# A change to a kernel

A Trainium2 kernel in raw Bass. Each change is traced through the code before it is run; then its result is given, and at the end why.

## The inputs

From the reference program:

~~~python
D_MODEL = 1024
BATCH = 1
SEQ = 1024
DEPTH = 2
PLE_DIM = 256
RET_HEADS = 6
RET_HEAD_DIM = 64
RET_WIDTH = RET_HEADS * RET_HEAD_DIM
POOL_WINDOWS = (2, 4, 8, 16)
POOL_GROUPS = len(POOL_WINDOWS)
POOL_GROUP_DIM = 64
POOL_WIDTH = POOL_GROUPS * POOL_GROUP_DIM
MLSTM_HEADS = 4
MLSTM_HEAD_DIM = 96
MLSTM_WIDTH = MLSTM_HEADS * MLSTM_HEAD_DIM
MLSTM_CONV = 4
MIX_WIDTH = RET_WIDTH + POOL_WIDTH + MLSTM_WIDTH
IN_WIDTH = 4 * RET_WIDTH + POOL_WIDTH + 4 * MLSTM_WIDTH + 2 * MLSTM_HEADS
CHUNK = 128
D_FF = -(-8 * D_MODEL // (3 * 256)) * 256
ROPE_BASE = 10000.0
EPS = 1e-6
kernel_name = "hybrid_retention_pool_mlstm_block"
_drawn_inputs = setup_inputs
def setup_inputs(seed: int = 0) -> dict:
    key = jax.random.key(seed)
    ks = jax.random.split(key, 24)
    f32 = jnp.float32
    def nrm(k, shape, scale):
        return jax.random.normal(k, shape, f32) * scale
    def gain(k, shape):
        return 1.0 + 0.05 * jax.random.normal(k, shape, f32)
    return {
        "x": nrm(ks[0], (BATCH, SEQ, D_MODEL), 1.0),
        "p": nrm(ks[1], (DEPTH, BATCH, SEQ, PLE_DIM), 1.0),
        "positions": jnp.broadcast_to(jnp.arange(SEQ, dtype=jnp.int32), (BATCH, SEQ)),
        "norm_mix": gain(ks[2], (DEPTH, D_MODEL)),
        "w_in": nrm(ks[3], (DEPTH, D_MODEL, IN_WIDTH), D_MODEL ** -0.5),
        "ret_gn": gain(ks[4], (DEPTH, RET_WIDTH)),
        "pool_w": nrm(ks[5], (DEPTH, POOL_GROUPS, POOL_GROUP_DIM, POOL_GROUP_DIM), POOL_GROUP_DIM ** -0.5),
        "pool_scale": gain(ks[6], (DEPTH, POOL_WIDTH)),
        "conv_w": nrm(ks[7], (DEPTH, MLSTM_CONV, 2 * MLSTM_WIDTH), MLSTM_CONV ** -0.5),
        "conv_b": nrm(ks[8], (DEPTH, 2 * MLSTM_WIDTH), 0.02),
        "b_igate": nrm(ks[9], (DEPTH, MLSTM_HEADS), 0.1),
        "b_fgate": jnp.broadcast_to(jnp.linspace(3.0, 6.0, MLSTM_HEADS, dtype=f32), (DEPTH, MLSTM_HEADS)) + nrm(ks[10], (DEPTH, MLSTM_HEADS), 0.1),
        "mlstm_gn": gain(ks[11], (DEPTH, MLSTM_WIDTH)),
        "w_out": nrm(ks[12], (DEPTH, MIX_WIDTH, D_MODEL), MIX_WIDTH ** -0.5),
        "norm_ffn": gain(ks[13], (DEPTH, D_MODEL)),
        "w_gate_up": nrm(ks[14], (DEPTH, D_MODEL, 2 * D_FF), D_MODEL ** -0.5),
        "w_down": nrm(ks[15], (DEPTH, D_FF, D_MODEL), D_FF ** -0.5),
        "norm_ple": gain(ks[16], (DEPTH, D_MODEL)),
        "w_ple_gate": nrm(ks[17], (DEPTH, D_MODEL, D_MODEL), D_MODEL ** -0.5),
        "w_ple_proj": nrm(ks[18], (DEPTH, PLE_DIM, D_MODEL), PLE_DIM ** -0.5),
        "norm_final": gain(ks[19], (D_MODEL,)),
    }
def setup_inputs(seed=0):
    import zlib
    import numpy as np
    out = dict(_drawn_inputs(seed))
    spreads = {}
    factors = {'conv_b': 4.099,
     'b_igate': 200.0,
     'mlstm_gn': 2.725,
     'norm_ple': 5.67,
     'ret_gn': 3.118,
     'pool_scale': 2.94}
    for name, (base, spread) in spreads.items():
        noise = np.random.default_rng([zlib.crc32(name.encode()), seed]).standard_normal(out[name].shape)
        drawn = base * np.exp(spread * noise) if base else spread * noise
        out[name] = __import__('jax').numpy.asarray(drawn.astype(out[name].dtype))
    for name, factor in factors.items():
        out[name] = (out[name] * factor).astype(out[name].dtype)
    return out
~~~

## The kernel

This version passes the check below. Parts that the changes do not touch are left out, as marked.

~~~python
from contextlib import ExitStack
import numpy as np
import concourse.bass as bass
from concourse import mybir
F32 = mybir.dt.float32
F32R = mybir.dt.float32r
I32 = mybir.dt.int32
ACT = mybir.ActivationFunctionType
ALU = mybir.AluOpType
AX = mybir.AxisListType
P = 128
D = 1024
S = 1024
HALF = 512
# ... lines 15 to 18 left out
RW = RH * RD
PAIRS = RW // P
PW = 256
MH, MD = 4, 96
MW = MH * MD
MC = MW // P
CONV = 4
CHUNK = 128
NCH = S // CHUNK
# ... lines 28 to 33 left out
NBS = FT - NSTD
PARTS = [range(0, 8), range(8, 14), range(14, 22)]
U_GATES, U_MQ, U_MK, U_MV, U_MO, U_RG, U_POOL, U_RET, U_OUT, U_FFN = 0, 1, 4, 7, 10, 13, 16, 18, 27, 35
U_DN = U_FFN + 2 * NSTD
U_PROJ = U_DN + 8 * len(PARTS)
U_GATE = U_PROJ + 2
UNITS = U_GATE + 8
RING = 3
# ... lines 42 to 60 stand in the diff
A_CB = A_CW + 6 * CONV
A_GB = A_CB + 6
A_RG = A_GB + 1
A_PS = A_RG + PAIRS
A_MG = A_PS + 2
A_PW = A_MG + MC
# ... lines 67 to 97 left out
    return P * len(PARTS[part_of(u)[0]]) if U_DN <= u < U_PROJ else 1024
FILL0 = [sum(unit_fills(v) for v in range(u)) for u in range(UNITS + 1)]
# ... lines 100 to 108 stand in the diff
    "turn": lambda p: [(("kz", p, 0), 0), (("kz", p, 1), 1), (("vt", p, 0), 2), (("vt", p, 1), 3)],
    "scores": lambda p: [(("rs", p, e, h), 2 * e + h) for h in range(2) for e in range(2)],
# ... lines 111 to 117 left out
def plan_aux():
    table, order, per_bank = {}, 0, [0] * 4
    for item in MACRO:
# ... lines 121 to 126 left out
        for name, bank in fills:
            table[name] = (bank, order, per_bank[bank])
            order += 1
# ... lines 130 to 136 stand in the diff
def plan_weights():
    loads, occupant, took, raw_before = [], [None] * 6, {}, {}
    at, unit_turn, block_turn, last_in = 0, 0, 0, [None] * 4
# ... lines 140 to 146 left out
    for L in range(DEPTH):
# ... lines 148 to 165 left out
ROW_OF = {key: t for t, (key, _) in enumerate(LOADS)}
def ring_slot(L, u):
    return TOOK[("unit", L, u)][0]
class Signal:
    def __init__(self, sem, per_layer, start=0):
        self.sem, self.per_layer, self.start = sem, per_layer, start
    def at(self, layer, k):
# ... lines 173 to 178 stand in the diff
        def sb(name, shape, dt=F32):
            return ctx.enter_context(nc.sbuf_tensor(name, shape, dt))[:]
        def sem(name):
            return ctx.enter_context(nc.semaphore(name))
        XB = 4 * KC * S
# ... lines 184 to 186 left out
        hh_at, hl_at, x_at, mix_at, w_at = [arena_at + i * XB for i in range(5)]
# ... lines 188 to 190 left out
        const = sb("const", [P, C_ALL])
# ... lines 192 to 197 left out
        rows = sb("rows", [P, 2, S])
        small = sb("small", [P, 64])
        zero1 = sb("zero1", [P, 1])
        def at(name, offset, shape, dt=F32):
            return nc.alloc_sbuf_tensor_at(name, shape, dt, offset=offset)[:]
        hh = at("h_hi", hh_at, [P, KC, S], F32R)
        hl = at("h_lo", hl_at, [P, KC, S], F32R)
        hl_whole = at("h_whole", hl_at, [P, KC, S])
        x = at("x", x_at, [P, KC, S])
# ... lines 207 to 228 stand in the diff
        rw = [at(f"ret_t{i}", w_at + gw * i, [P, S]) for i in range(7)]
        keep_w = at("ffn_bw", w_at, [P, 2, 4, HALF], F32R)
        keep_b_whole = at("ffn_b_whole", mix_at, [P, 4, 4, HALF])
        keep_w_whole = at("ffn_bw_whole", w_at, [P, 2, 4, HALF])
        plo_whole = at("p_whole", w_at + 8192, [P, 2, S])
        sqr = at("squares", w_at + 16384, [P, 2, HALF])
        sg = at("silu_g", w_at + 16384, [P, 2, HALF])
        acc = at("square_sum", w_at + 20480, [P, 2, HALF])
        act_t = at("act", w_at + 20480, [P, 2, 2, HALF])
        diag = at("diag", w_at + 24576, [P, 2, 4, P])
        s_one = at("w_sum", w_at + 28672, [P, HALF])
        phi = at("p_hi", w_at, [P, 2, S], F32R)
# ... lines 241 to 248 stand in the diff
        ones = const[:, C_ONE:C_ONE + P]
        eps_c, one_c = small[:, 0:1], small[:, 1:2]
        mprev = small[0:MH, 8:8 + NCH]
        rt_c, rc_c = small[:, 16:24], small[:, 24:32]
        den_c, mean_c = small[:, 32:36], small[:, 40:44]
        stat = sb("stat", [P, NCH, MH])
# ... lines 255 to 267 left out
        aux_done = Signal(sem("aux_done"), AUX_FILLS)
        aux_emptied = [Signal(sem(f"aux_emptied{b}"), AUX_PER_BANK[b], 1) for b in range(4)]
# ... lines 270 to 288 left out
        act_hi_made = Signal(sem("act_hi_made"), FT)
        act_ready = Signal(sem("act_ready"), FT)
# ... lines 291 to 297 stand in the diff
        rc_sig = Signal(sem("token_rstd"), 6)
        ml_rt = Signal(sem("ml_root"), 1)
        ret_rstd = Signal(sem("ret_rstd"), 2 * PAIRS)
        ret_sq = Signal(sem("ret_squares"), 2 * PAIRS)
# ... lines 302 to 307 left out
        vec_step = Signal(sem("vec_step"), VEC_STEPS)
# ... lines 309 to 326 left out
        def aux_at(L, name):
            return aux_done.at(L, AUX[name][1] + 1)
        def aux_read(name):
            return aux_emptied[AUX[name][0]].sem
        def aux_read_at(L, name):
            return aux_emptied[AUX[name][0]].at(L, AUX[name][2] + 1)
        def aux_free_at(L, name):
            return aux_emptied[AUX[name][0]].at(L, AUX[name][2])
        def mark_at(L, name):
            return vec_step.at(L, marks[name])
        def pbank(u, k):
            return proj[:, (FILL0[u] + k) % 4, :]
        def abank(name):
            return aux[:, AUX[name][0], :]
# ... lines 341 to 373 left out
        def banks_of(b):
            group = proj if (NBS - 1 - b) % 2 else aux
            first = (FILL0[U_DN] - 4) % 4 if group is proj else 0
# ... lines 377 to 382 stand in the diff
            return a11, a12, a11, s_one, a21, a12, a22
        def operand_slot(L, b, i):
            at6 = TOOK[("block", L, b, i)][0]
            o = slice(HALF * (at6 % 2), HALF * (at6 % 2) + HALF)
# ... lines 387 to 392 left out
        def _(v):
            steps = [0]
            def count(mark=None):
                steps[0] += 1
                if mark is not None:
                    marks[mark] = steps[0]
            def step_at(L, mark=None):
                count(mark)
                return vec_step.at(L, steps[0])
            def norm_rows(L, i, halves_of=(0, 1)):
                for h in halves_of:
                    v.wait_ge(aux_read(("sum", i, h)), aux_read_at(L, ("sum", i, h)))
# ... lines 405 to 458 left out
            def angles(turn):
# ... lines 460 to 469 left out
                to, quarter_turn = ((1, 0.0), (2, 0.25))[turn]
# ... lines 471 to 477 left out
            def evacuate(L, u, k):
                v.wait_ge(filled(u, k), filled_at(L, u, k))
                src, scale, sl = pbank(u, k), rstd[:, k, :], hs(k)
                if u == U_GATES:
                    src, scale, dst = src[0:64], scale[0:64], mix[0:64, 0, sl]
                elif u < U_MV:
                    dst = convraw[:, (u - U_MQ) % 2, CONV - 1 + HALF * k:CONV - 1 + HALF * k + HALF]
                elif u < U_MO:
                    j = u - U_MV
                    dst = vm[:, 4 * k:4 * k + 4, P * j:P * j + P]
                    src = src.rearrange("p (n c) -> p n c", c=P)
                    scale = scale.rearrange("p (n c) -> p n c", c=P)
                elif u < U_RG:
                    dst = mix[:, 5 + u - U_MO, sl]
                elif u < U_POOL:
                    dst = mix[:, u - U_RG, sl]
                elif u < U_RET:
                    dst = mix[:, 3 + u - U_POOL, sl]
                else:
                    p, w = divmod(u - U_RET, 3)
                    dst = rqkv[:, p % 2, w, sl]
                v.tensor_tensor(dst, src, scale, ALU.mult).then_inc(emptied[bank(u, k)].sem, 1)
            def conv(L, c):
                u = U_MQ + c
                if c == 0 and L > 0:
# ... lines 503 to 509 stand in the diff
                for t in (2, 1, 0):
                    v.scalar_tensor_tensor(dst, r[:, t:t + S], w[t], dst, ALU.mult, ALU.add).then_inc(vec_step.sem, 1)
                    v.wait_ge(vec_step.sem, step_at(L, ("conv", c) if t == 0 else None))
            def running(L, src, bufs, op):
                for i in range(7):
                    sh, dst = 1 << i, bufs[i % 2]
                    a = src.rearrange("p (n c) -> p n c", c=CHUNK)
                    o = dst.rearrange("p (n c) -> p n c", c=CHUNK)
# ... lines 518 to 526 left out
            def gate_rows_1(L):
                v.wait_ge(emptied[bank(U_GATES, 0)].sem, emptied_at(L, U_GATES, 0))
                v.wait_ge(emptied[bank(U_GATES, 1)].sem, emptied_at(L, U_GATES, 1))
                v.tensor_scalar(m_[1][R4], m_[0][32:32 + MH], par[32:32 + MH, A_GB:A_GB + 1], None, ALU.add).then_inc(vec_step.sem, 1)
# ... lines 531 to 538 left out
            def gate_rows_3(L):
                u, bc = rows[R4, 0, :], m_[3][R4]
                v.scalar_tensor_tensor(u, m_[0][R4], par[R4, A_GB:A_GB + 1], bc, ALU.add, ALU.subtract).then_inc(vec_step.sem, 1)
                v.wait_ge(vec_step.sem, step_at(L))
                running(L, u, [m_[4][R4], m_[2][R4]], ALU.max)
            def gate_rows_4(L):
                u, bc, cm = rows[R4, 0, :], m_[3][R4], m_[4][R4]
                bc3, cm3 = bc.rearrange(by_chunk, c=CHUNK), cm.rearrange(by_chunk, c=CHUNK)
                for n in range(NCH - 1):
                    v.scalar_tensor_tensor(mprev[:, n + 1:n + 2], mprev[:, n:n + 1], cm3[:, n, CHUNK - 1:],
                                           bc3[:, n, CHUNK - 1:], ALU.max, ALU.add).then_inc(vec_step.sem, 1)
                    v.wait_ge(vec_step.sem, step_at(L))
                mp = mprev.unsqueeze(2).to_broadcast([MH, NCH, CHUNK])
                big = m_[2][R4].rearrange(by_chunk, c=CHUNK)
# ... lines 553 to 559 stand in the diff
                v.wait_ge(vec_step.sem, step_at(L, "m_row"))
                v.tensor_tensor(m_[3][R4].rearrange(by_chunk, c=CHUNK), u.rearrange(by_chunk, c=CHUNK),
                                big[:, :, CHUNK - 1:].to_broadcast([MH, NCH, CHUNK]), ALU.subtract).then_inc(vec_step.sem, 1)
                v.wait_ge(vec_step.sem, step_at(L, "pw_log"))
            def gate_rows_5(L):
                v.wait_ge(row_act.sem, row_act.at(L, 3))
                v.tensor_scalar(rows[64:64 + MH, 0, :], m_[0][R4], MSCALE, None, ALU.mult).then_inc(vec_step.sem, 1)
                v.wait_ge(vec_step.sem, step_at(L))
# ... lines 568 to 620 stand in the diff
                                       dmat.rearrange("p h c -> p (h c)"), ALU.mult,
                                       ALU.mult).then_inc(aux_emptied[3].sem, 1)
            def ml_b(L, n):
                E = MD + 1
                v.wait_ge(aux_done.sem, aux_at(L, ("int", n)))
                v.tensor_tensor(tnum[:, :, :], abank(("int", n))[:, 0:MH * E].rearrange("p (h e) -> p h e", h=MH),
                                tt[:, n, 2, :].unsqueeze(2).to_broadcast([P, MH, E]),
                                ALU.mult).then_inc(aux_emptied[1].sem, 1)
                v.wait_ge(aux_read(("int", n)), aux_read_at(L, ("int", n)))
# ... lines 630 to 646 stand in the diff
                v.wait_ge(vec_step.sem, step_at(L))
                v.tensor_tensor(den_c, den_c, tt[:, n, 3, :], ALU.max).then_inc(vec_step.sem, 1)
# ... lines 649 to 652 left out
                v.tensor_tensor(hx, num[:, :, 0:MD], den_c.unsqueeze(2).to_broadcast([P, MH, MD]),
                                ALU.mult).then_inc(vec_step.sem, 1)
                v.wait_ge(vec_step.sem, step_at(L))
                v.tensor_reduce(mean_c, hx, AX.X, ALU.add).then_inc(vec_step.sem, 1)
                v.wait_ge(vec_step.sem, step_at(L))
                v.tensor_scalar(mean_c, mean_c, -1.0 / MD, None, ALU.mult).then_inc(vec_step.sem, 1)
                v.wait_ge(vec_step.sem, step_at(L))
                v.tensor_tensor(hx, hx, mean_c.unsqueeze(2).to_broadcast([P, MH, MD]), ALU.add).then_inc(vec_step.sem, 1)
                v.wait_ge(vec_step.sem, step_at(L))
                v.tensor_tensor(tnum[:, :, 0:MD], hx, hx, ALU.mult).then_inc(vec_step.sem, 1)
                v.wait_ge(vec_step.sem, step_at(L))
                v.tensor_reduce(stat[:, n, :], tnum[:, :, 0:MD], AX.X, ALU.add).then_inc(vec_step.sem, 1)
# ... lines 665 to 738 left out
            def turn(L, p):
                for h in range(2):
# ... lines 741 to 743 left out
                    dst = KZ[:, hs(h)].rearrange("p (n e d) -> p n e d", n=4, e=2)
# ... lines 745 to 752 left out
            def scores(L, p):
# ... lines 754 to 757 left out
                for h in range(2):
                    for e in range(2):
                        dst = SC0.rearrange("p (n c) -> p n c", c=P) if e == 0 else sc1[:, :, :]
# ... lines 761 to 1044 left out
        def _(a):
# ... lines 1046 to 1086 left out
            def load_pair(L, q, i):
                f = PARTS[q][2 * i]
                to = pair_place(i + 4 if q == 1 else i)[2]
# ... lines 1090 to 1102 left out
            def ffn_blocks(L):
                for b in range(NBS):
                    x_bank, z_bank, y_bank = banks_of(b)
                    last = b == NBS - 1
# ... lines 1107 to 1169 left out
            for c in range(KC):
                a.wait_ge(x_landed[c], 16)
                a.activation(hh[:, c, :], x[:, c, :], ACT.Copy, scale=mix_gain[:, c:c + 1]).then_inc(first_hi, 1)
# ... lines 1173 to 1175 left out
            for L in range(DEPTH):
# ... lines 1177 to 1181 left out
                for item in MACRO:
                    what, args = item[0], item[1:]
                    if what == "norm":
# ... lines 1185 to 1191 left out
                        if L == 0:
                            a.wait_ge(unit_done.sem, unit_done.at(L, 2))
                            for h in range(2):
                                a.dma_start(posi[64 * h:64 * h + 64, :],
# ... lines 1196 to 1201 stand in the diff
                            a.wait_ge(row_act.sem, row_act.at(L, 1))
# ... lines 1203 to 1208 stand in the diff
                            a.activation(rows[96:96 + MH, 0, :], mix[0:MH, 4, :], ACT.Exp,
                                         scale=-1.0).then_inc(row_act.sem, 1)
# ... lines 1211 to 1219 stand in the diff
                                    r = slice(64 * h, 64 * h + 64)
                                    a.activation(table[r, hs(h)], ang[r, 1 + i, :], ACT.Sin).then_inc(pre_act, 1)
                            for i, table in enumerate((sinT, cosT) if L == 0 else ()):
# ... lines 1223 to 1226 left out
                    elif what == "ml_cols":
                        for b in range(4):
                            a.wait_ge(aux_done.sem, aux_at(L, ("tt", b)))
# ... lines 1230 to 1238 stand in the diff
                        if n == 0:
# ... lines 1240 to 1248 stand in the diff
                            a.dma_start(turns_d, turns[:, :, :]).then_inc(turns_kept, 16)
                        for i, c in enumerate((5, 6, 7, 0, 1, 2)):
# ... lines 1251 to 1253 left out
                            a.activation(mix[:, c, :], mix[:, c, :], ACT.Sigmoid if i < 3 else ACT.Silu).then_inc(gated.sem, 1)
                        a.wait_ge(vec_step.sem, mark_at(L, ("ml_var", NCH - 1)))
                        a.activation(stat[:, :, :], stat[:, :, :], ACT.Sqrt, bias=eps_c,
                                     scale=1.0 / MD).then_inc(ml_rt.sem, 1)
                    elif what == "pool":
                        for j in range(2):
                            for h in range(2):
                                name = ("pm", j, h)
                                a.wait_ge(aux_done.sem, aux_at(L, name))
                                a.activation(mix[:, 3 + j, hs(h)], abank(name), ACT.Copy,
                                             scale=par[:, A_PS + j:A_PS + j + 1]).then_inc(aux_read(name), 1)
                    elif what == "turn":
                        p = args[0]
                        for h in range(2):
                            name = ("vt", p, h)
                            a.wait_ge(aux_done.sem, aux_at(L, name))
                            a.activation(VT[:, hs(h)], abank(name), ACT.Copy).then_inc(aux_read(name), 1)
                        if p == PAIRS - 1:
                            a.wait_ge(vec_step.sem, mark_at(L, ("cos_part", p, 0)))
# ... lines 1273 to 1370 left out
        def _(sp):
# ... lines 1372 to 1383 left out
        def _(g):
# ... lines 1385 to 1416 left out
            def block_operands(L, b):
                a11, a12, _, s1, a21, _, a22 = block_weights(L, b)
# ... lines 1419 to 1441 left out
        def _(pe):
# ... lines 1443 to 1449 left out
            def product(out, u, slot_w, col, ks, rhi, rlo, ready=None):
                last = None
                for i, (k, wk) in enumerate(ks):
                    if ready is not None:
                        ready(i, k)
                    last = three_passes(out, slot_w, wk + col, rhi(k), rlo(k), i == 0, i == len(ks) - 1)
# ... lines 1456 to 1585 left out
            for L in range(DEPTH):
                for item in MACRO:
# ... lines 1588 to 1601 left out
                    elif what == "ml_cols":
                        pe.wait_ge(vec_step.sem, mark_at(L, "rows_end"))
                        pe.wait_ge(row_act.sem, row_act.at(L, 5))
                        for b in range(4):
                            pe.wait_ge(aux_read(("tt", b)), aux_free_at(L, ("tt", b)))
                            for n in (2 * b, 2 * b + 1):
                                for s in range(2):
# ... lines 1609 to 1648 stand in the diff
                        cs, E = slice(P * n, P * n + P), MD + 1
                        pe.wait_ge(aux_read(("ms", n)), aux_read_at(L, ("ms", n)))
                        pe.wait_ge(aux_read(("tv", n)), aux_read_at(L, ("tv", n)))
                        pe.wait_ge(aux_read(("num", n)), aux_free_at(L, ("num", n)))
                        for h in range(MH):
                            ins = pe.matmul(abank(("num", n))[:, E * h:E * h + E], smat[:, h, :], vx[:, n % 2, h, :],
# ... lines 1655 to 1680 stand in the diff
                                name = ("yt", j, h)
                                pe.wait_ge(vec_step.sem, mark_at(L, ("ml_y", 4 * h + 3)))
                                pe.wait_ge(aux_read(name), aux_free_at(L, name))
                                for n in range(4):
                                    ins = pe.transpose(abank(name)[:, P * n:P * n + P], vm[:, 4 * h + n, P * j:P * j + P], ident)
                                ins.then_inc(aux_done.sem, 1)
                    elif what == "pool":
                        for j in range(2):
                            pe.wait_ge(vec_step.sem, mark_at(L, ("pooled", j)))
                            for h in range(2):
                                name = ("pm", j, h)
                                pe.wait_ge(aux_read(name), aux_free_at(L, name))
                                pe.matmul(abank(name), par[:, A_PW + P * j:A_PW + P * j + P],
                                                   mix[:, 3 + j, hs(h)], start=True, stop=True).then_inc(aux_done.sem, 1)
                    elif what == "rope":
                        p = args[0]
                        for w, nm in ((1, "pk"), (0, "pq")):
                            for h in range(2):
                                pe.wait_ge(emptied[bank(U_RET + 3 * p + w, h)].sem, emptied_at(L, U_RET + 3 * p + w, h))
                                pe.wait_ge(aux_read((nm, p, h)), aux_free_at(L, (nm, p, h)))
                                pe.matmul(abank((nm, p, h)), const[:, C_PERM:C_PERM + P],
                                                   rqkv[:, p % 2, w, hs(h)], start=True, stop=True).then_inc(aux_done.sem, 1)
                    elif what == "turn":
                        p = args[0]
                        for h in range(2):
                            name = ("kz", p, h)
                            pe.wait_ge(vec_step.sem, mark_at(L, ("roped", p, 1, h)))
# ... lines 1708 to 1832 left out
def constants():
# ... lines 1834 to 1847 left out
    for h in range(RH):
        rel = i[None, :] - i[:, None]
        c[:, C_DEC + P * h:C_DEC + P * h + P] = np.where(rel >= 0, RSCALE * gamma[h] ** np.maximum(rel, 0), 0.0)
        c[:, C_ZETA + h] = RSCALE * gamma[h] ** (CHUNK - 1 - i)
    for p in range(PAIRS):
# ... lines 1853 to 1867 stand in the diff
def pack_weights(w_in, w_out, w_gate_up, w_down, w_ple_gate, w_ple_proj):
# ... lines 1869 to 1872 left out
    def wide(u, w, row, col):
        out[ROW_OF[("unit", 0, u)]] = by_partition(w[row:row + 2 * P, col:col + HALF]).reshape(P, 1024)
# ... lines 1875 to 1917 left out
        after = f(norm_mix)[i + 1] if i + 1 < DEPTH else f(norm_final)
# ... lines 1919 to 1947 left out
~~~

## The check

Each version is built for the chip and then run in the instruction-level simulator with its race detector on. The run must end, and the outputs must be finite and agree with the reference within bounds. A version can fail by a data race, a semaphore race, a deadlock, NaN or inf, wrong values, a read of memory that it has not written, or a refusal by the build. The simulator fills memory that was never written with NaN and refuses most reads of bytes that still belong to an earlier tile.

## Change 1, to the kernel above

~~~diff
--- before.py
+++ after.py
@@ -42,19 +42,16 @@
 PRODUCTS = 7 * NBS
 M_A11, M_A12, M_S2, M_S1, M_S3, M_S4, M_A22 = range(7)
 BLOCKS = [(0, 0, 0, 96), (1, 0, 96, 128), (1, 1, 0, 64), (2, 1, 64, 128), (2, 2, 0, 32), (3, 2, 32, 128)]
-NB = len(BLOCKS)
 MIX_ORDER = [5, 6, 7, 3, 4, 0, 1, 2]
 EARLY = MIX_ORDER[:-1]
 C_ID, C_ONE, C_PERM, C_CEN, C_MEAN, C_NEG = [i * P for i in range(6)]
 C_DEC = 6 * P
 C_XI = C_DEC + RH * P
-C_SEL = C_XI + PAIRS * P
-C_ZETA = C_SEL + MH * P
+C_ZETA = C_XI + PAIRS * P
 C_GAM = C_ZETA + RH
 C_INVC = C_GAM + PAIRS
 C_INVW = C_INVC + 2 * 16
-C_BLK = C_INVW + 2
-C_PART = C_BLK + NB
+C_PART = C_INVW + 2
 C_ALL = C_PART + 1
 A_FFN, A_PLE, A_NEXT = 0, 8, 16
 A_CW = 24
@@ -100,9 +97,9 @@
 FILLS = FILL0[UNITS]
 FILLS_TOLD = FILLS - UNITS
 STAGE_FILLS = {
-    "ml_cols": lambda *a: [(("tt", b), b) for b in range(4)] + [(("so",), 0)],
-    "ml_a": lambda n: [(("tk", n), 0), (("tv", n), 1), (("mb", n), 2), (("ms", n), 3)],
-    "ml_b": lambda n: [(("num", n), 0), (("int", n), 1)] + ([(("kv0", n), 2), (("kv1", n), 3)] if n < NCH - 1 else []),
+    "ml_cols": lambda *a: [(("tt", b), b) for b in range(4)],
+    "ml_a": lambda n: [(("tk", n), 0), (("tv", n), 1), (("ms", n), 3)],
+    "ml_b": lambda n: [(("num", n), 0), (("int", n), 1)] + ([(("kv", n), 2)] if n < NCH - 1 else []),
     "ml_fin": lambda *a: [(("yt", j, h), (2 * j + h) % 4) for j in range(MC) for h in range(2)],
     "pool": lambda *a: [(("pm", j, h), 2 * j + h) for j in range(2) for h in range(2)],
     "rope": lambda p: [(("pk", p, 0), 0), (("pk", p, 1), 1), (("pq", p, 0), 2), (("pq", p, 1), 3)],
@@ -130,7 +127,7 @@
             per_bank[bank] += 1
     return table, order, per_bank
 AUX, AUX_FILLS, AUX_PER_BANK = plan_aux()
-VEC_STEPS = 348
+VEC_STEPS = 283
 OUT_LAST = [m for m in range(4, KC)] + [m for m in range(4)]
 FFN_PIECES = [(c, h) for c in range(KC) for h in range(2) if h == 0 or c % 2] + [(c, 1) for c in range(0, KC, 2)]
 PLE_PIECES = [(c, h) for c in range(4, KC) for h in range(2)] + [(c, h) for h in range(2) for c in range(4)]
@@ -173,6 +170,7 @@
         return layer * self.per_layer + (k + self.start)
 def build(nc, w_d, x_d, p_d, pos_d, const_d, par_d, early_d, out_d):
     spill_d = nc.dram_tensor("x_spill", (P, KC, S), F32, kind="Internal").ap()
+    rows_d = nc.dram_tensor("rows_spill", (MH, S + NCH), F32, kind="Internal").ap()
     act_d = nc.dram_tensor("act_spill", (P, FT, S), F32, kind="Internal").ap()
     turns_d = nc.dram_tensor("turns_spill", (P, 2, S), F32, kind="Internal").ap()
     with ExitStack() as ctx:
@@ -207,22 +205,22 @@
         mix = at("mix", mix_at, [P, KC, S])
         keep_b = at("ffn_b", mix_at, [P, 4, 4, HALF], F32R)
         pp = at("ple_in", mix_at, [P, KC, S])
-        qk = at("ml_qk", x_at, [P, 6, S])
+        qk = at("ml_qk", x_at, [P, 2 * MH, S])
         gw = 4 * S
         t_at = x_at + 6 * gw
-        dmat = at("ml_d", t_at, [P, MH, P])
-        smat = at("ml_s", t_at + 2048, [P, MH, P])
-        num = at("ml_num", t_at + 4096, [P, MH, MD + 1])
-        tnum = at("ml_tmp", t_at + 5664, [P, MH, MD + 1])
         pool_t = at("pool_t", t_at, [P, 2, S])
         vm = at("ml_v", w_at, [P, NCH, MW])
         convraw = at("conv_raw", w_at + 12288, [P, 2, S + CONV - 1])
-        kw = at("ml_kw", w_at + 12288, [P, NB, P])
-        cst = at("ml_c", w_at + 15360, [P, 2, NB, MD + 1])
-        tt = at("ml_cols", w_at + 20032, [P, NCH, 5, MH])
-        so6 = at("ml_so", w_at + 20672, [P, NB, NCH])
-        vx = at("ml_vx", w_at + 20864, [P, 2, MH, MD + 1])
-        km = at("ml_km", w_at + 23968, [P, 2, NB, P])
+        ctmp = at("conv_out", w_at + 20544, [P, 2, S])
+        kw = at("ml_kw", w_at + 12288, [P, MH, MD])
+        cst = at("ml_c", w_at + 13824, [P, 2, MH, MD + 1])
+        tt = at("ml_cols", w_at + 16960, [P, NCH, 5, MH])
+        so4 = at("ml_so", w_at + 17600, [P, MH, NCH])
+        vx = at("ml_vx", w_at + 17728, [P, 2, MH, MD + 1])
+        dmat = at("ml_d", w_at + 20864, [P, MH, P])
+        smat = at("ml_s", w_at + 22912, [P, MH, P])
+        num = at("ml_num", w_at + 24960, [P, MH, MD + 1])
+        tnum = at("ml_tmp", w_at + 26528, [P, MH, MD + 1])
         rqkv = at("ret_qkv", x_at, [P, 2, 3, S])
         sc1 = at("ret_s1", t_at, [P, NCH, P])
         rst = at("ret_state", t_at + gw, [P, NCH, RD])
@@ -241,8 +239,8 @@
         plo = at("p_lo", w_at + 8192, [P, 2, S], F32R)
         psg = at("ple_sig", w_at, [P, 2, HALF])
         pt = at("ple_t", w_at + 4096, [P, 2, HALF])
-        ang = at("ang", t_at, [P, 4, HALF])
-        posi = at("posi", t_at + 3 * 2048, [P, HALF], I32)
+        ang = at("ang", mix_at + 6 * 4 * S, [P, 4, HALF])
+        posi = at("posi", mix_at + 6 * 4 * S + 3 * 2048, [P, HALF], I32)
         proj = ctx.enter_context(nc.psum_tensor("proj", [P, 4, HALF], F32))
         aux = ctx.enter_context(nc.psum_tensor("aux", [P, 4, HALF], F32))
         ident = const[:, C_ID:C_ID + P]
@@ -291,7 +289,11 @@
         turns_kept, turns_back = sem("turns_kept"), sem("turns_back")
         h_hi = Signal(sem("h_hi_made"), 64)
         h_ready = Signal(sem("h_ready"), 64)
-        silu_made = Signal(sem("qk_ready"), 6)
+        silu_made = Signal(sem("qk_ready"), 2 * MH)
+        heads_moved = [Signal(sem(f"heads_moved{i}"), 96) for i in range(2)]
+        rows_kept, ends_spread = Signal(sem("rows_kept"), 32), Signal(sem("ends_spread"), 16 * MH)
+        d_rows = Signal(sem("d_rows_landed"), 16 * MH * NCH)
+        d_log = Signal(sem("d_log_made"), NCH)
         row_act = Signal(sem("row_funcs"), 5)
         d_exp = Signal(sem("d_exp"), NCH)
         gated = Signal(sem("gate_funcs"), 6)
@@ -377,6 +379,8 @@
             return [group[:, (first + k) % 4, :] for k in range(3)]
         def halves(tile):
             return tile[:, 0:HALF], tile[:, HALF:2 * HALF]
+        def moved_at(L, c):
+            return heads_moved[c % 2].at(L, 32 * (c // 2 + 1))
         raws = [raw[:, 0, :], raw[:, 1, :], cosT, sinT]
         def block_weights(L, b):
             (a11, a12), (a21, a22) = [halves(raws[LANDED[("block", L, b, tile)][0]]) for tile in range(2)]
@@ -503,7 +507,9 @@
                     v.wait_ge(spilled, L * 16)
                 v.wait_ge(emptied[bank(u, 0)].sem, emptied_at(L, u, 0))
                 v.wait_ge(emptied[bank(u, 1)].sem, emptied_at(L, u, 1))
-                r, dst = convraw[:, c % 2, :], qk[:, c, :]
+                r, dst = convraw[:, c % 2, :], ctmp[:, c % 2, :]
+                if c >= 2:
+                    v.wait_ge(heads_moved[c % 2].sem, moved_at(L, c - 2))
                 w = [par[:, A_CW + CONV * c + t:A_CW + CONV * c + t + 1] for t in range(CONV)]
                 v.tensor_scalar(dst, r[:, 3:3 + S], w[3], par[:, A_CB + c:A_CB + c + 1], ALU.mult, ALU.add).then_inc(vec_step.sem, 1)
                 v.wait_ge(vec_step.sem, step_at(L))
@@ -553,7 +559,7 @@
                 v.tensor_tensor(big, mp, cm3, ALU.max).then_inc(vec_step.sem, 1)
                 v.wait_ge(vec_step.sem, step_at(L))
                 v.tensor_scalar(rows[32:32 + MH, 0, :], m_[2][R4], -1.0, None, ALU.mult).then_inc(vec_step.sem, 1)
-                v.wait_ge(vec_step.sem, step_at(L))
+                v.wait_ge(vec_step.sem, step_at(L, "minus_big"))
                 v.tensor_tensor(m_[1][R4].rearrange(by_chunk, c=CHUNK), mp, big, ALU.subtract).then_inc(vec_step.sem, 1)
                 v.wait_ge(vec_step.sem, step_at(L, "inter_log"))
                 v.tensor_tensor(m_[4][R4], bc, m_[2][R4], ALU.add).then_inc(vec_step.sem, 1)
@@ -568,53 +574,31 @@
                 v.tensor_copy(rows[32:32 + MH, 1, 0:NCH],
                               m_[0][R4].rearrange(by_chunk, c=CHUNK)[:, :, CHUNK - 1]).then_inc(vec_step.sem, 1)
                 v.wait_ge(vec_step.sem, step_at(L, "rows_end"))
-            def key_blocks(L, n):
-                if n >= 2:
-                    v.wait_ge(aux_done.sem, aux_at(L, ("ms", n - 2)))
-                for j in range(MC):
-                    b = slice(2 * j, 2 * j + 2)
-                    v.tensor_tensor(km[:, n % 2, b, :], qk[:, 3 + j:4 + j, P * n:P * n + P].to_broadcast([P, 2, P]),
-                                    const[:, C_BLK + 2 * j:C_BLK + 2 * j + 2].unsqueeze(2).to_broadcast([P, 2, P]),
-                                    ALU.mult).then_inc(vec_step.sem, 1)
-                    count(("key_blocks", n))
             def ml_a(L, n):
                 if n == 0:
                     if L == 0:
                         v.wait_ge(pre_act, 4)
-                    v.wait_ge(silu_made.sem, silu_made.at(L, 6))
-                    key_blocks(L, 0)
-                    v.memset(kw[:, :, :], 0.0).then_inc(vec_step.sem, 1)
-                    v.wait_ge(vec_step.sem, step_at(L))
                     v.memset(cst[:, 0, :, :], 0.0).then_inc(vec_step.sem, 1)
                     v.wait_ge(vec_step.sem, step_at(L, "c_zero"))
                     v.memset(vx[:, :, :, MD:MD + 1], 1.0).then_inc(vec_step.sem, 1)
                     v.wait_ge(vec_step.sem, step_at(L, "vx_ones"))
                     for b in range(4):
                         v.wait_ge(aux_read(("tt", b)), aux_read_at(L, ("tt", b)))
-                    v.wait_ge(aux_read(("so",)), aux_read_at(L, ("so",)))
+                    v.wait_ge(ends_spread.sem, ends_spread.at(L, 16 * MH))
                 v.wait_ge(aux_done.sem, aux_at(L, ("tk", n)))
                 if n > 0:
-                    v.wait_ge(aux_done.sem, aux_at(L, ("kv1", n - 1)))
-                for b, (h, j, r0, r1) in enumerate(BLOCKS):
-                    ins = v.tensor_scalar(kw[:, b, r0:r1], abank(("tk", n))[:, P * j + r0:P * j + r1],
-                                          tt[:, n, 4, h:h + 1], None, ALU.mult)
-                    if b < NB - 1:
-                        ins.then_inc(vec_step.sem, 1)
-                        count(("kw_first", n))
-                    else:
-                        ins.then_inc(aux_emptied[0].sem, 1)
-                v.wait_ge(aux_done.sem, aux_at(L, ("mb", n)))
-                mb = abank(("mb", n)).rearrange("p (h c) -> p h c", h=MH)
-                if n < NCH - 1:
-                    key_blocks(L, n + 1)
+                    v.wait_ge(aux_done.sem, aux_at(L, ("kv", n - 1)))
+                v.tensor_tensor(kw[:, :, :], abank(("tk", n))[:, 0:MW].rearrange("p (h d) -> p h d", h=MH),
+                                tt[:, n, 4, :].unsqueeze(2).to_broadcast([P, MH, MD]), ALU.mult).then_inc(aux_emptied[0].sem, 1)
+                v.wait_ge(d_rows.sem, d_rows.at(L, 16 * MH * (n + 1)))
                 for h in range(MH):
-                    ins = v.scalar_tensor_tensor(dmat[:, h, :], mb[:, h, :], tt[:, n, 0, h:h + 1],
+                    ins = v.scalar_tensor_tensor(dmat[:, h, :], dmat[:, h, :], tt[:, n, 0, h:h + 1],
                                                  const[:, C_NEG:C_NEG + P], ALU.add, ALU.add)
                     if h < MH - 1:
                         ins.then_inc(vec_step.sem, 1)
                         count()
                     else:
-                        ins.then_inc(aux_emptied[2].sem, 1)
+                        ins.then_inc(d_log.sem, 1)
                 v.wait_ge(aux_done.sem, aux_at(L, ("ms", n)))
                 v.wait_ge(d_exp.sem, d_exp.at(L, n + 1))
                 v.scalar_tensor_tensor(smat.rearrange("p h c -> p (h c)"), abank(("ms", n)), MSCALE,
@@ -630,17 +614,14 @@
                 v.tensor_tensor(num[:, :, :], abank(("num", n))[:, 0:MH * E].rearrange("p (h e) -> p h e", h=MH),
                                 tnum[:, :, :], ALU.add).then_inc(aux_emptied[0].sem, 1)
                 if n < NCH - 1:
-                    a, b = cst[:, n % 2, :, :], cst[:, (n + 1) % 2, :, :]
+                    a, b = cst[0:MD, n % 2, :, :], cst[0:MD, (n + 1) % 2, :, :]
                     if n > 0:
-                        v.wait_ge(aux_read(("kv0", n - 1)), aux_read_at(L, ("kv0", n - 1)))
-                        v.wait_ge(aux_read(("kv1", n - 1)), aux_read_at(L, ("kv1", n - 1)))
-                    v.tensor_tensor(b, a, so6[:, :, n:n + 1].to_broadcast([P, NB, E]), ALU.mult).then_inc(vec_step.sem, 1)
+                        v.wait_ge(aux_read(("kv", n - 1)), aux_read_at(L, ("kv", n - 1)))
+                    v.tensor_tensor(b, a, so4[0:MD, :, n:n + 1].to_broadcast([MD, MH, E]), ALU.mult).then_inc(vec_step.sem, 1)
                     v.wait_ge(vec_step.sem, step_at(L))
-                    for i in range(2):
-                        v.wait_ge(aux_done.sem, aux_at(L, (f"kv{i}", n)))
-                        v.tensor_tensor(b[:, 3 * i:3 * i + 3, :], b[:, 3 * i:3 * i + 3, :],
-                                        abank((f"kv{i}", n))[:, 0:3 * E].rearrange("p (b e) -> p b e", b=3),
-                                        ALU.add).then_inc(aux_emptied[2 + i].sem, 1)
+                    v.wait_ge(aux_done.sem, aux_at(L, ("kv", n)))
+                    v.tensor_tensor(b, b, abank(("kv", n))[0:MD, 0:MH * E].rearrange("p (h e) -> p h e", h=MH),
+                                    ALU.add).then_inc(aux_emptied[2].sem, 1)
                 v.wait_ge(aux_read(("num", n)), aux_read_at(L, ("num", n)))
                 den3 = den_c.unsqueeze(2)
                 v.scalar_tensor_tensor(den3, num[:, :, MD:E], -1.0, num[:, :, MD:E], ALU.mult, ALU.max).then_inc(vec_step.sem, 1)
@@ -1196,6 +1177,14 @@
                                             pos_d[hs(h)].partition_broadcast(64)).then_inc(pos_landed, 16)
                     elif what == "unit":
                         u = args[0]
+                        if U_MQ < u <= U_MV:
+                            c = u - U_MQ - 1
+                            a.wait_ge(vec_step.sem, mark_at(L, ("conv", c)))
+                            for h, j, r0, r1 in BLOCKS:
+                                if j == c % MC:
+                                    to = P * j + r0 - MD * h
+                                    a.dma_start(qk[to:to + r1 - r0, MH * (c // MC) + h, :],
+                                                ctmp[r0:r1, c % 2, :]).then_inc(heads_moved[c % 2].sem, 16)
                         if u == U_MQ + 1:
                             a.wait_ge(vec_step.sem, mark_at(L, "neg_abs"))
                             a.activation(mix[0:MH, 3, :], mix[0:MH, 3, :], ACT.Exp).then_inc(row_act.sem, 1)
@@ -1203,6 +1192,8 @@
                             a.activation(mix[0:MH, 3, :], mix[0:MH, 3, :], ACT.Ln,
                                          bias=one_c[0:MH]).then_inc(row_act.sem, 1)
                         if u == U_MV + 1:
+                            a.wait_ge(vec_step.sem, mark_at(L, "minus_big"))
+                            a.dma_start(rows_d[:, 0:S], rows[32:32 + MH, 0, :]).then_inc(rows_kept.sem, 16)
                             a.wait_ge(vec_step.sem, mark_at(L, "inter_log"))
                             a.activation(mix[0:MH, 0, :], mix[0:MH, 1, :], ACT.Exp).then_inc(row_act.sem, 1)
                             a.wait_ge(vec_step.sem, mark_at(L, "m_row"))
@@ -1211,9 +1202,18 @@
                             a.wait_ge(vec_step.sem, mark_at(L, "pw_log"))
                             a.activation(rows[0:MH, 1, :], mix[0:MH, 3, :], ACT.Exp).then_inc(row_act.sem, 1)
                         if u == U_MV + 2:
-                            for c in range(6):
-                                a.wait_ge(vec_step.sem, mark_at(L, ("conv", c)))
-                                a.activation(qk[:, c, :], qk[:, c, :], ACT.Silu).then_inc(silu_made.sem, 1)
+                            for i in range(2 * MH):
+                                for c in range(MC * (i // MH), MC * (i // MH) + min(i % MH, MC - 1) + 1):
+                                    a.wait_ge(heads_moved[c % 2].sem, moved_at(L, c))
+                                a.activation(qk[0:MD, i, :], qk[0:MD, i, :], ACT.Silu).then_inc(silu_made.sem, 1)
+                            a.wait_ge(rows_kept.sem, rows_kept.at(L, 16))
+                            for h in range(MH):
+                                a.dma_start(dmat[:, h, :], rows_d[h, 0:P].partition_broadcast(P)).then_inc(d_rows.sem, 16)
+                            a.wait_ge(vec_step.sem, mark_at(L, "rows_end"))
+                            a.dma_start(rows_d[:, S:S + NCH], rows[32:32 + MH, 1, 0:NCH]).then_inc(rows_kept.sem, 16)
+                            a.wait_ge(rows_kept.sem, rows_kept.at(L, 32))
+                            for h in range(MH):
+                                a.dma_start(so4[:, h, :], rows_d[h, S:S + NCH].partition_broadcast(P)).then_inc(ends_spread.sem, 16)
                             for i, table in enumerate((sinT, cosT) if L == 0 else ()):
                                 a.wait_ge(trig_step, 9 + 7 * i)
                                 for h in range(2):
@@ -1230,9 +1230,6 @@
                             src = abank(("tt", b)).rearrange("p (n q h) -> p n q h", n=2, q=8)
                             a.activation(tt[:, 2 * b:2 * b + 2, :, :], src[:, :, 0:5, 0:MH],
                                          ACT.Copy).then_inc(aux_emptied[b].sem, 1)
-                        a.wait_ge(aux_done.sem, aux_at(L, ("so",)))
-                        a.activation(so6.rearrange("p b n -> p (b n)"), abank(("so",))[:, 0:NB * NCH],
-                                     ACT.Copy).then_inc(aux_emptied[0].sem, 1)
                     elif what == "ml_a":
                         n = args[0]
                         a.wait_ge(aux_done.sem, aux_at(L, ("tv", n)))
@@ -1240,9 +1237,13 @@
                             a.wait_ge(vec_step.sem, mark_at(L, "vx_ones"))
                         a.activation(vx[:, n % 2, :, 0:MD], abank(("tv", n))[:, 0:MW].rearrange("p (h d) -> p h d", h=MH),
                                      ACT.Copy).then_inc(aux_emptied[1].sem, 1)
-                        a.wait_ge(aux_read(("mb", n)), aux_read_at(L, ("mb", n)))
+                        a.wait_ge(d_log.sem, d_log.at(L, n + 1))
                         a.activation(dmat.rearrange("p h c -> p (h c)"), dmat.rearrange("p h c -> p (h c)"),
                                      ACT.Exp).then_inc(d_exp.sem, 1)
+                        if n < NCH - 1:
+                            a.wait_ge(aux_read(("ms", n)), aux_read_at(L, ("ms", n)))
+                            for h in range(MH):
+                                a.dma_start(dmat[:, h, :], rows_d[h, P * (n + 1):P * (n + 2)].partition_broadcast(P)).then_inc(d_rows.sem, 16)
                     elif what == "gate_funcs":
                         if L == 0:
                             a.wait_ge(trig_spread, 64)
@@ -1609,40 +1610,26 @@
                                     o = (n % 2) * 256 + s * P
                                     ins = pe.transpose(abank(("tt", b))[:, o:o + P], rows[:, s, P * n:P * n + P], ident)
                             ins.then_inc(aux_done.sem, 1)
-                        pe.wait_ge(aux_read(("so",)), aux_free_at(L, ("so",)))
-                        for i, (h, *_) in enumerate(BLOCKS):
-                            ins = pe.matmul(abank(("so",))[:, NCH * i:NCH * i + NCH],
-                                            const[32:32 + MH, C_SEL + P * h:C_SEL + P * h + P],
-                                            rows[32:32 + MH, 1, 0:NCH], start=True, stop=True)
-                        ins.then_inc(aux_done.sem, 1)
                     elif what == "ml_a":
                         n = args[0]
                         cs = slice(P * n, P * n + P)
                         if n == 0:
-                            pe.wait_ge(silu_made.sem, silu_made.at(L, 6))
+                            pe.wait_ge(silu_made.sem, silu_made.at(L, 2 * MH))
                             for u in range(U_MV, U_MO):
                                 pe.wait_ge(emptied[bank(u, 0)].sem, emptied_at(L, u, 0))
                                 pe.wait_ge(emptied[bank(u, 1)].sem, emptied_at(L, u, 1))
                         pe.wait_ge(aux_read(("tk", n)), aux_free_at(L, ("tk", n)))
-                        for j in range(MC):
-                            ins = pe.transpose(abank(("tk", n))[:, P * j:P * j + P], qk[:, 3 + j, cs], ident)
+                        for h in range(MH):
+                            ins = pe.transpose(abank(("tk", n))[:, MD * h:MD * h + MD], qk[0:MD, MH + h, cs], ident[0:MD, 0:MD])
                         ins.then_inc(aux_done.sem, 1)
                         pe.wait_ge(aux_read(("tv", n)), aux_free_at(L, ("tv", n)))
                         for j in range(MC):
                             ins = pe.transpose(abank(("tv", n))[:, P * j:P * j + P], vm[:, n, P * j:P * j + P], ident)
                         ins.then_inc(aux_done.sem, 1)
-                        pe.wait_ge(aux_read(("mb", n)), aux_free_at(L, ("mb", n)))
+                        pe.wait_ge(aux_read(("ms", n)), aux_free_at(L, ("ms", n)))
                         for h in range(MH):
-                            ins = pe.matmul(abank(("mb", n))[:, P * h:P * h + P],
-                                            const[32:32 + MH, C_SEL + P * h:C_SEL + P * h + P],
-                                            rows[32:32 + MH, 0, cs], start=True, stop=True)
-                        ins.then_inc(aux_done.sem, 1)
-                        pe.wait_ge(aux_read(("ms", n)), aux_free_at(L, ("ms", n)))
-                        pe.wait_ge(vec_step.sem, mark_at(L, ("key_blocks", n)))
-                        for b, (h, j, *_) in enumerate(BLOCKS):
-                            ins = pe.matmul(abank(("ms", n))[:, P * h:P * h + P], km[:, n % 2, b, :], qk[:, j, cs],
-                                            start=b == 0 or BLOCKS[b - 1][0] != h,
-                                            stop=b == NB - 1 or BLOCKS[b + 1][0] != h)
+                            ins = pe.matmul(abank(("ms", n))[:, P * h:P * h + P], qk[0:MD, MH + h, cs], qk[0:MD, h, cs],
+                                            start=True, stop=True)
                         ins.then_inc(aux_done.sem, 1)
                     elif what == "ml_b":
                         n = args[0]
@@ -1655,26 +1642,21 @@
                                             start=True, stop=True)
                         ins.then_inc(aux_done.sem, 1)
                         if n > 0:
-                            pe.wait_ge(aux_read(("kv0", n - 1)), aux_read_at(L, ("kv0", n - 1)))
-                            pe.wait_ge(aux_read(("kv1", n - 1)), aux_read_at(L, ("kv1", n - 1)))
+                            pe.wait_ge(aux_read(("kv", n - 1)), aux_read_at(L, ("kv", n - 1)))
                         else:
                             pe.wait_ge(vec_step.sem, mark_at(L, "c_zero"))
                         pe.wait_ge(aux_read(("int", n)), aux_free_at(L, ("int", n)))
-                        for b, (h, j, *_) in enumerate(BLOCKS):
-                            ins = pe.matmul(abank(("int", n))[:, E * h:E * h + E], qk[:, j, cs], cst[:, n % 2, b, :],
-                                            start=b == 0 or BLOCKS[b - 1][0] != h,
-                                            stop=b == NB - 1 or BLOCKS[b + 1][0] != h)
+                        for h in range(MH):
+                            ins = pe.matmul(abank(("int", n))[:, E * h:E * h + E], qk[0:MD, h, cs], cst[0:MD, n % 2, h, :],
+                                            start=True, stop=True)
                         ins.then_inc(aux_done.sem, 1)
                         if n < NCH - 1:
-                            pe.wait_ge(vec_step.sem, mark_at(L, ("kw_first", n)))
                             pe.wait_ge(aux_read(("tk", n)), aux_read_at(L, ("tk", n)))
-                            for i in range(2):
-                                pe.wait_ge(aux_read((f"kv{i}", n)), aux_free_at(L, (f"kv{i}", n)))
-                                for b in range(3):
-                                    h = BLOCKS[3 * i + b][0]
-                                    ins = pe.matmul(abank((f"kv{i}", n))[:, E * b:E * b + E], kw[:, 3 * i + b, :],
-                                                    vx[:, n % 2, h, :], start=True, stop=True)
-                                ins.then_inc(aux_done.sem, 1)
+                            pe.wait_ge(aux_read(("kv", n)), aux_free_at(L, ("kv", n)))
+                            for h in range(MH):
+                                ins = pe.matmul(abank(("kv", n))[0:MD, E * h:E * h + E], kw[:, h, :],
+                                                vx[:, n % 2, h, :], start=True, stop=True)
+                            ins.then_inc(aux_done.sem, 1)
                     elif what == "ml_fin":
                         for j in range(MC):
                             for h in range(2):
@@ -1853,15 +1835,11 @@
         g = gamma[2 * p + i // RD]
         c[:, C_XI + P * p:C_XI + P * p + P] = g[:, None] ** (i[None, :] + 1)
         c[:, C_GAM + p] = g ** CHUNK
-    for h in range(MH):
-        c[32 + h, C_SEL + P * h:C_SEL + P * h + P] = 1.0
     for j in range(2):
         w = np.array([2.0, 4.0, 8.0, 16.0])[2 * j + i // 64]
         c[:, C_INVC + 16 * j:C_INVC + 16 * j + 16] = 1.0 / np.minimum(np.arange(1, 17)[None, :], w[:, None])
         c[:, C_INVW + j] = 1.0 / w
     c[:, C_PART] = 1.0 / D
-    for b, (_, _, first, last) in enumerate(BLOCKS):
-        c[first:last, C_BLK + b] = 1.0
     return c.astype(np.float32)
 def by_partition(a):
     return np.ascontiguousarray(np.moveaxis(a.reshape((-1, P) + a.shape[1:]), 0, 1))
~~~

### Trace

1. The hunks, in order.
 - Constants: `NB`, `C_SEL` and `C_BLK` go and later offsets shrink.
 - `STAGE_FILLS`: `so` and `mb` go; `kv0`/`kv1` become `kv` in bank 2.
 - `VEC_STEPS` goes from 348 to 283.
 - `rows_d` in DRAM is added.
 - Arena: `qk` gets 8 slots; `ctmp`, `so4`, `dmat`, `smat`, `num`, `tnum`, `vx` and others move into the `w_at` region; `ang` and `posi` move into `mix` slots 6 and 7.
 - New signals: `heads_moved`, `rows_kept`, `ends_spread`, `d_rows`, `d_log`.
 - `conv` writes `ctmp`; the mark `minus_big` is added.
 - Vector `ml_a`/`ml_b`: key blocks go, with the `silu_made` wait.
 - ScalarE: head-move DMAs, SiLU per head, row broadcasts, later `dmat` reloads.
 - TensorE: 96-row operands per head. Constant fill lines go.

2. Do the counts agree? Per layer the removed vector steps are 3*8 = 24 key blocks, 1 `kw` memset, and 5*8 = 40 `kw` pieces, which is 65. 348 - 65 = 283. Fill tables are computed from `STAGE_FILLS`, and TensorE's order tk, tv, ms, then num, int, kv matches. Closed.

3. Do the head moves land correctly? `to = P*j + r0 - MD*h` gives 0, 0, 32, 0, 64, 0 for the six blocks, with sizes 96, 32, 64, 64, 32, 96. Head 1 fills 0..31 then 32..95; head 2 fills 0..63 then 64..95. Each c issues two DMAs, 32 counts; c = 0, 2, 4 give 96 on signal 0. SiLU slot 0 waits for c 0; slot 2 for 0..2; slot 7 for 3..5. Rows 96..127 are never read, since every use takes `0:MD`.

4. Can two moves share a count wrongly? The Trainium skill on DMA says two DMAs in flight on one semaphore can satisfy a wait early. The move of c = 2 is issued after its `("conv", 2)` mark, and conv 2 first waits for `moved_at(L, 0)`, the full 32. Only the pair of one c is in flight per signal, and the wait asks for both. That closes the semaphore question.

5. Row broadcasts: `rows_kept` is waited at 16 before the first `dmat` loads, and at 32 after the second store. `d_rows` takes 4*16 = 64 per chunk, 512 per layer. Chunk n+1 is issued only after `aux_read(("ms", n))`, which the `smat` operation increments after reading `dmat`; `smat` itself follows the wait for chunk n. Waits of 64, 128, ..., 512 are unambiguous. `d_log` releases the exponential after all four vector writes, which are issued in order on that engine.

6. TensorE shapes: the tk transpose takes [96, 128] with a 96x96 identity into 384 columns; `int` writes 4*97 = 388 columns; kv takes 96 output partitions. All fit one 512-column bank. `cst` is zeroed before `int` of chunk 0, and the vector touches only `0:MD` of the other half. Closed.

7. Bytes relative to `w_at`: `convraw` 12288..20504; `ctmp` 20544..28736, halves at 20544 and 24640; `kw` 12288..13824; `cst` ..16928; `tt` 16960..17600; `so4` ..17728; `vx` 17728..20832; `dmat` 20864..22912; `smat` ..24960; `num` ..26512; `tnum` 26528..28080. So `vx`, `dmat`, `smat`, `num` and `tnum` share bytes with `ctmp`.

8. Is `dmat` loaded over a live `ctmp`? ScalarE's SiLU loop waits for all six moves before it issues those loads. `smat`, `num` and `tnum` follow the vector's `d_rows` wait, so they inherit that order. `so4` over `convraw` is also behind all conv marks.

9. Is `vx` equally covered? Its ones are written by `v.memset(vx[:, :, :, MD:MD + 1], 1.0)`. The last column, slot 1 head 3, is element 388 + 291 + 96 = 775, at 17728 + 3100 = 20828. That is 284 bytes into `ctmp` half 0, column 71. Half 0 last held c = 4, read by its two move DMAs, issued by ScalarE at unit 6.

10. What orders those reads before the memset? The vector's waits on `heads_moved` are for c - 2 only: conv 2 to 5 wait for 0 to 3. So it never waits for c = 4 there. The old `v.wait_ge(silu_made.sem, silu_made.at(L, 6))` before the memsets is deleted. `ends_spread` and the tk wait, which descend from the SiLU loop, stand after the memset.

11. Layer 0: `if L == 0: v.wait_ge(pre_act, 4)` precedes the memset, and ScalarE's sine work is in the unit U_MV+2 item after the SiLU loop. That loop waited for c = 4, so layer 0 is ordered.

12. Layer 1: the `pre_act` branch is not taken. `gate_rows_5` waits for `row_act` 3, from unit U_MV+1, before ScalarE's waits for the moves at U_MV+2. The step waits are the vector's own. Thus no printed wait links the c = 4 move's completion to the memset. Issue on ScalarE's queue is no completion, as the Trainium skill on DMA says; only the full semaphore count is. A left-out dependency of a later unit's fill on ScalarE could still supply an order, and it is not printed.

13. `ang` in `mix` slots 6 and 7: `evacuate` writes them for units 11 and 12. The `pre_act` wait guards this only if `ml_a(0)` precedes those evacuations; `MACRO` is left out, so this stays open. Does `pool_t` hit key heads 2 and 3 in `qk` slots 6 and 7? The old `tnum` lay there too, so pooling came after the last `ml_b`, whose operands need chunk 7's key reads complete. Closed.

14. Deadlock: ScalarE at U_MV+2 now waits for `rows_end`; its printed precursors include vector work, and `row_act` values and head moves that ScalarE has already produced. No cycle appears in the printed lines.

15. Weighing: counts, shapes and new semaphores hold. The fault met first is the layer 1 write of `vx` at byte 20828 beside the DMA read of `ctmp` for c = 4. Nothing printed orders the two, whatever the timing, so the forecast is a data race reported by the detector.

Verdict before the run: it fails with a data race (chance of passing: 22 in 100).

### Result

The version failed with a data race.

~~~text
RaceCondition: Single-core race (core 0)
WRITE(ml_vx_65) without proper synchronization with prior op READ(conv_out_60) that updates heads_moved0 to 176, but this WRITE only waited on heads_moved0 >= 160. The prior op is SDMA packets on HWDGE queue of Activation (qActDynamicHW) engines 0,1,2,3,4,5,6,7,8,9,10,11,12,13,14,15 (#116 on engine 0).
Prior Instruction I-5655 : ACT DMACopy wait:S[vec_step]>=336 out=[dt.float32@ml_qk_56_set+267264:[[8192, 64], [1, 1024]]] in=[dt.float32@conv_out_60_set:[[2048, 64], [1, 1024]]] queue=qActDynamicHW mode=Copy oob_is_err=True cce_op=AluOpType.bypass single_packet=False ant_dge_precooked=False  update:S[heads_moved0]+=16
Current Instruction I-2378 : DVE Memset wait:S[vec_step]>=355 out=[dt.float32@ml_vx_65_set+96:[[776, 128], [97, 8]]] mode=Const constant=1065353216  update:S[vec_step]++1
~~~

## Trying a fix

Steps 9, 10 and 12 found it. The write of `ml_vx_65` is the ones memset. In layer 1, `heads_moved0` 160 is 96 + 64, conv 4's wait for c = 2; 176 marks the first `conv_out_60` move of c = 4. The memset needs the full 192; half 1 lies beyond `vx`.

~~~diff
--- before.py
+++ after.py
@@ -581,4 +581,5 @@
                     v.memset(cst[:, 0, :, :], 0.0).then_inc(vec_step.sem, 1)
                     v.wait_ge(vec_step.sem, step_at(L, "c_zero"))
+                    v.wait_ge(heads_moved[0].sem, moved_at(L, 4))
                     v.memset(vx[:, :, :, MD:MD + 1], 1.0).then_inc(vec_step.sem, 1)
                     v.wait_ge(vec_step.sem, step_at(L, "vx_ones"))
~~~

`moved_at(L, 4)` is 96 in layer 0 and 192 in layer 1, the full count of both c = 4 moves, so the memset follows their reads. ScalarE issues them at unit 6 on marks the vector has already made, so no cycle or step count arises. `dmat`, `smat`, `num` and `tnum` follow `d_rows`, issued after all six moves. The report is in layer 1, which suggests layer 0 ran clean this far; a later layer 1 fault or wrong values in left-out lines could still show. Chance of passing: 73 in 100.

The patched version passed the check.

The run confirms the added wait in the simulator with its race detector on; the patched version was not run on a chip. The patch cures the fault: the wait asks for the full count of the c = 4 moves and no later event. It gives up only the overlap of those moves with the ones memset in layer 1. "so no cycle" also rests on the left-out `MACRO` placing unit 6 before `ml_a(0)`, which the finished run bears out.

## Why change 1 failed

The rule comes from the code, with the Trainium skill on DMA: a transfer's issue or a part of its semaphore count does not show that it has finished; its full semaphore count does. Before the change `vx` shared no bytes with a buffer that a DMA reads in this stage, since conv wrote `qk` directly, and `v.wait_ge(silu_made.sem, silu_made.at(L, 6))` stood before the memsets.

A chip could be harmed too: a late move would carry 1.0 into the keys at token 71, as the input of their SiLU. No chip run shows it (not run), and the other work in between makes it likely rare.

The trace in hindsight. The forecast before the run was right, for the reported cause. Steps 9 to 12 decided it and hold. The message's 355 for the memset is 283 + 72, so layer 1. Step 1 is loose in one point, since `vx` (at 20864) and `so6` (at 20672), which `so4` replaces, already lay in the `w_at` region and only move down within it. Step 12 left room for an unprinted order; the result shows none exists. Step 13 rested on the left-out `MACRO` for `ang` in `mix` slots 6 and 7, and the patched version, which leaves that placement as it is, settles that doubt for the simulator.

To carry over. When a buffer is moved over one that a DMA reads, or a wait before its first write is deleted, check in every layer that this write is ordered after the full count of the last DMA that reads the shared bytes, not only of an earlier one. The writer may wait for that count itself or for an event that follows it, as layer 0 does through `pre_act`.
